# Start-up reworked: layer-0 memory K and V weights merged into one streamed unit, with input loads, first splits and norm work rescheduled around it

A Trainium2 kernel in Tile, reviewed for correctness before it was run.

## The reference

~~~python
import jax, jax.numpy as jnp
from jax import lax
import numpy as np
D_MODEL = 2048
BATCH = 1
SEQ = 256
DEPTH = 2
N_MEM = 256
EPS = 1e-6
SC_WIDTH = 1024
SC_KERNEL = 3
SSD_HEADS = 32
SSD_HEAD_DIM = 64
SSD_WIDTH = SSD_HEADS * SSD_HEAD_DIM
SSD_STATE = 128
SSD_GROUPS = 4
SSD_CONV = 4
SSD_CHUNK = 128
SSD_CONV_DIM = SSD_WIDTH + 2 * SSD_GROUPS * SSD_STATE
DT_MIN = 0.001
DT_MAX = 0.1
MLA_HEADS = 16
MLA_Q_RANK = 768
MLA_KV_RANK = 512
MLA_NOPE = 128
MLA_ROPE = 64
MLA_V = 128
MLA_WIDTH = MLA_HEADS * MLA_V
ROPE_THETA = 10000.0
Q_BLOCK = 128
MEM_HEADS = 4
MEM_HEAD_DIM = 128
MEM_WIDTH = MEM_HEADS * MEM_HEAD_DIM
EVEN_SPLITS = (SC_WIDTH, SC_WIDTH, SC_WIDTH, SC_WIDTH,
               SSD_WIDTH, SSD_CONV_DIM, SSD_HEADS, MEM_WIDTH, MEM_WIDTH)
EVEN_IN = sum(EVEN_SPLITS)
EVEN_OUT = SC_WIDTH + SSD_WIDTH + MEM_WIDTH
ODD_SPLITS = (MLA_Q_RANK, MLA_KV_RANK, MLA_ROPE, MLA_WIDTH, MEM_WIDTH, MEM_WIDTH)
ODD_IN = sum(ODD_SPLITS)
ODD_OUT = MLA_WIDTH + MEM_WIDTH
kernel_name = "hybrid_shortconv_ssd_mla_memory"
def _split(t, sizes):
    idx = [int(i) for i in np.cumsum(sizes)[:-1]]
    return jnp.split(t, idx, axis=-1)
def rms_norm(x, w):
    xf = x.astype(jnp.float32)
    y = xf * lax.rsqrt(jnp.mean(xf * xf, axis=-1, keepdims=True) + EPS)
    return (y * w.astype(jnp.float32)).astype(x.dtype)
def causal_depthwise_conv(u, w):
    k_w, c = w.shape
    return lax.conv_general_dilated(
        u, w.reshape(k_w, 1, c).astype(u.dtype), window_strides=(1,),
        padding=[(k_w - 1, 0)], dimension_numbers=("NWC", "WIO", "NWC"),
        feature_group_count=c)
def rope(t, pos):
    half = MLA_ROPE // 2
    inv = ROPE_THETA ** (-jnp.arange(half, dtype=jnp.float32) / half)
    ang = pos.astype(jnp.float32)[..., None] * inv
    cos = jnp.cos(ang)[:, :, None, :]
    sin = jnp.sin(ang)[:, :, None, :]
    t1 = t[..., :half].astype(jnp.float32)
    t2 = t[..., half:].astype(jnp.float32)
    return jnp.concatenate([t1 * cos - t2 * sin, t1 * sin + t2 * cos], axis=-1).astype(t.dtype)
def memory_attention(q, mem_n, w_mk, w_mv):
    b_, l_, _ = q.shape
    qh = q.reshape(b_, l_, MEM_HEADS, MEM_HEAD_DIM)
    k = (mem_n @ w_mk).reshape(b_, -1, MEM_HEADS, MEM_HEAD_DIM)
    v = (mem_n @ w_mv).reshape(b_, -1, MEM_HEADS, MEM_HEAD_DIM)
    s = jnp.einsum('bqhd,bkhd->bhqk', qh, k).astype(jnp.float32) * (MEM_HEAD_DIM ** -0.5)
    p = jax.nn.softmax(s, axis=-1).astype(v.dtype)
    o = jnp.einsum('bhqk,bkhd->bqhd', p, v)
    return o.reshape(b_, l_, MEM_WIDTH)
def ssd_chunked(xs, dt, a, bm, cm):
    b_, l_, h_, p_ = xs.shape
    nc = l_ // SSD_CHUNK
    hpg = h_ // SSD_GROUPS
    xdt = (xs * dt[..., None]).reshape(b_, nc, SSD_CHUNK, SSD_GROUPS, hpg, p_)
    bm = bm.reshape(b_, nc, SSD_CHUNK, SSD_GROUPS, SSD_STATE)
    cm = cm.reshape(b_, nc, SSD_CHUNK, SSD_GROUPS, SSD_STATE)
    a_cum = jnp.cumsum((dt * a).reshape(b_, nc, SSD_CHUNK, SSD_GROUPS, hpg), axis=2)
    seg = a_cum[:, :, :, None] - a_cum[:, :, None, :]
    causal = (jnp.arange(SSD_CHUNK)[:, None] >= jnp.arange(SSD_CHUNK)[None, :])[:, :, None, None]
    decay = jnp.exp(jnp.where(causal, seg, -jnp.inf))
    cb = jnp.einsum('bcqgn,bckgn->bcqkg', cm, bm)
    y_diag = jnp.einsum('bcqkg,bcqkgh,bckghp->bcqghp', cb, decay, xdt)
    decay_to_end = jnp.exp(a_cum[:, :, -1:] - a_cum)
    states = jnp.einsum('bckgn,bckgh,bckghp->bcghpn', bm, decay_to_end, xdt)
    chunk_decay = jnp.exp(a_cum[:, :, -1])
    def step(s, inp):
        st, dec = inp
        return s * dec[..., None, None] + st, s
    init = jnp.zeros((b_, SSD_GROUPS, hpg, p_, SSD_STATE), jnp.float32)
    _, s_enter = lax.scan(step, init, (jnp.moveaxis(states, 1, 0), jnp.moveaxis(chunk_decay, 1, 0)))
    s_enter = jnp.moveaxis(s_enter, 0, 1)
    y_off = jnp.einsum('bcqgn,bcghpn,bcqgh->bcqghp', cm, s_enter, jnp.exp(a_cum))
    return (y_diag + y_off).reshape(b_, l_, h_, p_)
def causal_block_attention(q, k, v):
    b_, l_, h_, dk = q.shape
    nb = l_ // Q_BLOCK
    scale = dk ** -0.5
    qb = jnp.moveaxis(q.reshape(b_, nb, Q_BLOCK, h_, dk), 1, 0)
    k_pos = jnp.arange(l_)
    def one_block(args):
        q_blk, i = args
        s = jnp.einsum('bqhd,bkhd->bhqk', q_blk, k).astype(jnp.float32) * scale
        q_pos = i * Q_BLOCK + jnp.arange(Q_BLOCK)
        s = jnp.where(k_pos[None, :] <= q_pos[:, None], s, -jnp.inf)
        p = jax.nn.softmax(s, axis=-1).astype(v.dtype)
        return jnp.einsum('bhqk,bkhv->bqhv', p, v)
    o = lax.map(one_block, (qb, jnp.arange(nb)))
    return jnp.moveaxis(o, 0, 1).reshape(b_, l_, h_ * v.shape[-1])
def even_layer(x, mem_n, norm_w, w_in, sc_conv_w, ssd_conv_w, ssd_conv_b, ssd_dt_bias,
               ssd_a_log, ssd_d, ssd_norm_w, w_mk, w_mv, w_out):
    b_, l_, _ = x.shape
    h = rms_norm(x, norm_w)
    proj = h @ w_in
    sc_b, sc_c, sc_v, sc_z, ssd_z, ssd_xbc, ssd_dt, mq, mz = _split(proj, EVEN_SPLITS)
    y_a = sc_b * causal_depthwise_conv(sc_c * sc_v, sc_conv_w)
    y_a = y_a * jax.nn.silu(sc_z)
    xbc = jax.nn.silu(causal_depthwise_conv(ssd_xbc, ssd_conv_w) + ssd_conv_b)
    xs, bm, cm = _split(xbc, (SSD_WIDTH, SSD_GROUPS * SSD_STATE, SSD_GROUPS * SSD_STATE))
    xs = xs.reshape(b_, l_, SSD_HEADS, SSD_HEAD_DIM).astype(jnp.float32)
    bm = bm.reshape(b_, l_, SSD_GROUPS, SSD_STATE).astype(jnp.float32)
    cm = cm.reshape(b_, l_, SSD_GROUPS, SSD_STATE).astype(jnp.float32)
    dt = jax.nn.softplus(ssd_dt.astype(jnp.float32) + ssd_dt_bias.astype(jnp.float32))
    a = -jnp.exp(ssd_a_log.astype(jnp.float32))
    y_b = ssd_chunked(xs, dt, a, bm, cm) + xs * ssd_d.astype(jnp.float32)[:, None]
    y_b = y_b.reshape(b_, l_, SSD_WIDTH) * jax.nn.silu(ssd_z.astype(jnp.float32))
    y_b = y_b.reshape(b_, l_, SSD_GROUPS, SSD_WIDTH // SSD_GROUPS)
    y_b = y_b * lax.rsqrt(jnp.mean(y_b * y_b, axis=-1, keepdims=True) + EPS)
    y_b = (y_b.reshape(b_, l_, SSD_WIDTH) * ssd_norm_w.astype(jnp.float32)).astype(x.dtype)
    y_m = memory_attention(mq, mem_n, w_mk, w_mv) * jax.nn.silu(mz)
    return x + jnp.concatenate([y_a, y_b, y_m], axis=-1) @ w_out
def odd_layer(x, mem_n, positions, norm_w, w_in, mla_q_norm_w, mla_kv_norm_w, mla_w_uq,
              mla_w_ukv, w_mk, w_mv, w_out):
    b_, l_, _ = x.shape
    h = rms_norm(x, norm_w)
    proj = h @ w_in
    c_q, c_kv, k_r, z_c, mq, mz = _split(proj, ODD_SPLITS)
    q = (rms_norm(c_q, mla_q_norm_w) @ mla_w_uq).reshape(b_, l_, MLA_HEADS, MLA_NOPE + MLA_ROPE)
    kv = (rms_norm(c_kv, mla_kv_norm_w) @ mla_w_ukv).reshape(b_, l_, MLA_HEADS, MLA_NOPE + MLA_V)
    q_nope, q_rope = q[..., :MLA_NOPE], rope(q[..., MLA_NOPE:], positions)
    k_nope, v = kv[..., :MLA_NOPE], kv[..., MLA_NOPE:]
    k_rope = jnp.broadcast_to(rope(k_r[:, :, None, :], positions), (b_, l_, MLA_HEADS, MLA_ROPE))
    q_full = jnp.concatenate([q_nope, q_rope], axis=-1)
    k_full = jnp.concatenate([k_nope, k_rope], axis=-1)
    y_c = causal_block_attention(q_full, k_full, v) * jax.nn.silu(z_c)
    y_m = memory_attention(mq, mem_n, w_mk, w_mv) * jax.nn.silu(mz)
    return x + jnp.concatenate([y_c, y_m], axis=-1) @ w_out
def setup_inputs(seed: int = 0) -> dict:
    key = jax.random.key(seed)
    ks = jax.random.split(key, 32)
    f32 = jnp.float32
    def dense(k, fan_in, fan_out):
        return jax.random.normal(k, (fan_in, fan_out), f32) * fan_in ** -0.5
    def gain(k, n):
        return 1.0 + 0.05 * jax.random.normal(k, (n,), f32)
    x = jax.random.normal(ks[0], (BATCH, SEQ, D_MODEL), f32)
    mem = jax.random.normal(ks[1], (BATCH, N_MEM, D_MODEL), f32)
    offsets = jax.random.randint(ks[2], (BATCH, 1), 0, 4096, dtype=jnp.int32)
    positions = offsets + jnp.arange(SEQ, dtype=jnp.int32)[None, :]
    dt0 = jnp.exp(jax.random.uniform(ks[3], (SSD_HEADS,), f32) * (np.log(DT_MAX) - np.log(DT_MIN)) + np.log(DT_MIN))
    return {
        "x": x,
        "mem": mem,
        "positions": positions,
        "mem_norm_w": gain(ks[4], D_MODEL),
        "norm0_w": gain(ks[5], D_MODEL),
        "w_in0": dense(ks[6], D_MODEL, EVEN_IN),
        "sc_conv_w": jax.random.normal(ks[7], (SC_KERNEL, SC_WIDTH), f32) * SC_KERNEL ** -0.5,
        "ssd_conv_w": jax.random.normal(ks[8], (SSD_CONV, SSD_CONV_DIM), f32) * SSD_CONV ** -0.5,
        "ssd_conv_b": 0.01 * jax.random.normal(ks[9], (SSD_CONV_DIM,), f32),
        "ssd_dt_bias": dt0 + jnp.log(-jnp.expm1(-dt0)),
        "ssd_a_log": jnp.log(jax.random.uniform(ks[10], (SSD_HEADS,), f32, 1.0, 16.0)),
        "ssd_d": 1.0 + 0.1 * jax.random.normal(ks[11], (SSD_HEADS,), f32),
        "ssd_norm_w": gain(ks[12], SSD_WIDTH),
        "mem_k0": dense(ks[13], D_MODEL, MEM_WIDTH),
        "mem_v0": dense(ks[14], D_MODEL, MEM_WIDTH),
        "w_out0": dense(ks[15], EVEN_OUT, D_MODEL),
        "norm1_w": gain(ks[16], D_MODEL),
        "w_in1": dense(ks[17], D_MODEL, ODD_IN),
        "mla_q_norm_w": gain(ks[18], MLA_Q_RANK),
        "mla_kv_norm_w": gain(ks[19], MLA_KV_RANK),
        "mla_w_uq": dense(ks[20], MLA_Q_RANK, MLA_HEADS * (MLA_NOPE + MLA_ROPE)),
        "mla_w_ukv": dense(ks[21], MLA_KV_RANK, MLA_HEADS * (MLA_NOPE + MLA_V)),
        "mem_k1": dense(ks[22], D_MODEL, MEM_WIDTH),
        "mem_v1": dense(ks[23], D_MODEL, MEM_WIDTH),
        "w_out1": dense(ks[24], ODD_OUT, D_MODEL),
        "final_norm_w": gain(ks[25], D_MODEL),
    }
def reference(x, mem, positions, mem_norm_w, norm0_w, w_in0, sc_conv_w, ssd_conv_w, ssd_conv_b,
              ssd_dt_bias, ssd_a_log, ssd_d, ssd_norm_w, mem_k0, mem_v0, w_out0, norm1_w, w_in1,
              mla_q_norm_w, mla_kv_norm_w, mla_w_uq, mla_w_ukv, mem_k1, mem_v1, w_out1, final_norm_w):
    mem_n = rms_norm(mem, mem_norm_w)
    even_params = (norm0_w, w_in0, sc_conv_w, ssd_conv_w, ssd_conv_b, ssd_dt_bias, ssd_a_log,
                   ssd_d, ssd_norm_w, mem_k0, mem_v0, w_out0)
    odd_params = (norm1_w, w_in1, mla_q_norm_w, mla_kv_norm_w, mla_w_uq, mla_w_ukv,
                  mem_k1, mem_v1, w_out1)
    layer_params = [even_params, odd_params]
    for layer in range(DEPTH):
        if layer % 2 == 0:
            x = even_layer(x, mem_n, *layer_params[layer])
        else:
            x = odd_layer(x, mem_n, positions, *layer_params[layer])
    return rms_norm(x, final_norm_w)
_drawn_inputs = setup_inputs
def setup_inputs(seed=0):
    import zlib
    import numpy as np
    out = dict(_drawn_inputs(seed))
    spreads = {}
    factors = {'mem_norm_w': 8.0,
     'ssd_conv_b': 6.563,
     'mem_k0': 3.879,
     'mem_v0': 3.117,
     'norm1_w': 6.668,
     'mla_q_norm_w': 8.0,
     'mla_kv_norm_w': 8.0,
     'mem_k1': 3.298}
    for name, (base, spread) in spreads.items():
        noise = np.random.default_rng([zlib.crc32(name.encode()), seed]).standard_normal(out[name].shape)
        drawn = base * np.exp(spread * noise) if base else spread * noise
        out[name] = __import__('jax').numpy.asarray(drawn.astype(out[name].dtype))
    for name, factor in factors.items():
        out[name] = (out[name] * factor).astype(out[name].dtype)
    return out
~~~

## The kernel before

This version passed the check below.

Parts that the change does not touch are left out, as marked.

~~~python
from contextlib import ExitStack
import numpy as np
import concourse.bass as bass
import concourse.tile as tile
from concourse import mybir
from concourse.masks import make_identity
from concourse._compat import with_exitstack
F32 = mybir.dt.float32
F32R = mybir.dt.float32r
BF16 = mybir.dt.bfloat16
I32 = mybir.dt.int32
AF = mybir.ActivationFunctionType
ALU = mybir.AluOpType
AX = mybir.AxisListType
P = 128
T = 256
D = 2048
EPS = 1e-6
NEG = -1.0e30
MAGIC = 12582912.0
SPLIT_AHEAD = 2
RAMP = 1
LOAD_AHEAD = 2
SUB = 1024
RAW = 2048
N_SLOTS = 47
MEM_AHEAD = 1
X_LOAD = 4
N_WARM = 24
O_LATE = 12
O_TURN = 8
CN_LAG = 2
CK_LAG = 2
PCB_LAG = 4
MQ_LAG = 2
MS_LAG = 3
MP_LAG = 2
KN_LAG = 2
SM_LAG = 3
PV_LAG = 3
DT_LAG = 2
XS_LAG = 4
XS_BUFS = 3
M_BUFS = 2
YP_LAG = 2
XD_BUFS = 2
HP_SPLIT = 1
HP_EV = 200
_COLS = {}
_NCOL = 0
# ... lines 51 to 54 left out
_SSD_B = 16
_SSD_C = 20
def _inv_2pi_pieces():
    from fractions import Fraction
    pi = Fraction(31415926535897932384626433832795028841971693993751, 10 ** 49)
    c = 1 / (2 * pi)
    out = []
    e = 14
    for _ in range(5):
        q = int(c * 2 ** e)
        out.append(float(Fraction(q, 2 ** e)))
        c -= Fraction(q, 2 ** e)
        e += 12
    return out
class _Stream:
    def __init__(self, nc, pool, raw_bufs, w_bufs):
        self.nc, self.pool, self.raw_bufs, self.w_bufs = nc, pool, raw_bufs, w_bufs
        self.units, self.subs, self.raws = [], [], []
        self.n_load = self.n_split = 0
    def add(self, src, step, kts, mm, post, name, sub=SUB, pack=False):
        n = src.shape[1]
        assert n == step * kts
        ui = len(self.units)
        first = len(self.subs)
        off = 0
        while off < n:
            ln = min(RAW, n - off)
            ri = len(self.raws)
            self.raws.append(dict(src=src[:, off:off + ln], n=ln, name=f"{name}r{off}"))
            so = 0
            while so < ln:
                sl = min(sub, ln - so)
                self.subs.append(dict(raw=ri, off=so, n=sl, k0=(off + so) // step, step=step, pack=pack,
                                      name=f"{name}_{off + so}"))
                so += sl
            off += ln
        self.units.append(dict(first=first, last=len(self.subs), kts=kts, mm=mm, post=post, name=name))
    def _load(self, upto):
        while self.n_load < min(upto, len(self.raws)):
            r = self.raws[self.n_load]
            t = self.pool.tile([P, RAW], F32, name=f"raw_{r['name']}", tag="raw", bufs=self.raw_bufs)
            if self.n_load < 4:
                step = 512 if self.n_load == 0 else 1024
                for c in range(0, r["n"], step):
                    self.nc.sync.dma_start(t[:, c:c + step], r["src"][:, c:c + step])
                    self.hook(self.n_load * RAW + c, step)
            else:
                self.nc.sync.dma_start(t[:, :r["n"]], r["src"])
            r["t"] = t
            self.n_load += 1
    def _split(self, upto):
        while self.n_split < min(upto, len(self.subs)):
            s = self.subs[self.n_split]
            self._load(s["raw"] + 1)
            n = s["n"]
            src = self.raws[s["raw"]]["t"][:, s["off"]:s["off"] + n]
            h = self.pool.tile([P, SUB], F32R, name=f"wh_{s['name']}", tag="wh", bufs=self.w_bufs)
            if s["pack"]:
                hv = h[:, :2 * n].rearrange("p (k e c) -> p k e c", e=2, c=s["step"])
                sv = src.rearrange("p (k c) -> p k c", c=s["step"])
                self.nc.scalar.copy(hv[:, :, 0], sv)
                self.nc.vector.tensor_tensor(hv[:, :, 1], sv, hv.bitcast(F32)[:, :, 0], ALU.subtract)
                s["h"], s["l"], s["w"] = h, h, 2 * s["step"]
                self.n_split += 1
                continue
            s["w"] = s["step"]
            l = self.pool.tile([P, SUB], F32R, name=f"wl_{s['name']}", tag="wl", bufs=self.w_bufs)
            with self.tc.high_priority(HP_SPLIT):
                i1 = self.nc.scalar.copy(h[:, :n], src)
                i2 = self.nc.vector.tensor_tensor(l[:, :n], src, h.bitcast(F32)[:, :n], ALU.subtract)
            if self.n_split < 16:
                self.tc.keep_in_program_order(i1)
                self.tc.keep_in_program_order(i2)
            s["h"], s["l"] = h, l
            self.n_split += 1
    def prefetch(self):
        self._load(LOAD_AHEAD)
    def run(self):
        live = []
        for u in self.units:
            acc = None
            for si in range(u["first"], u["last"]):
                s = self.subs[si]
                self._split(si + 1 + min(SPLIT_AHEAD, max(si - RAMP, 0)))
                self._load(s["raw"] + 1 + LOAD_AHEAD)
                st = s["w"]
                for kk in range(s["n"] // s["step"]):
                    k = s["k0"] + kk
                    acc = u["mm"](acc, k, k == 0, k == u["kts"] - 1,
                                  s["h"][:, kk * st:(kk + 1) * st], s["l"][:, kk * st:(kk + 1) * st])
                live = [g for g in live if next(g, self) is not self]
            g = u["post"](acc)
            if g is not None and next(g, self) is not self:
                live.append(g)
        while live:
            live = [g for g in live if next(g, self) is not self]
@with_exitstack
def trunk_kernel(ctx, tc, a, out):
    nc = tc.nc
    V, A, G, PE = nc.vector, nc.scalar, nc.gpsimd, nc.tensor
    cst = ctx.enter_context(tc.tile_pool(name="cst", bufs=1))
    slot = ctx.enter_context(tc.tile_pool(name="slot", bufs=N_SLOTS))
    wp = ctx.enter_context(tc.tile_pool(name="wp", bufs=1))
    tp = ctx.enter_context(tc.tile_pool(name="tp", bufs=2))
    pmm = ctx.enter_context(tc.tile_pool(name="pmm", bufs=3, space=bass.MemoryType.PSUM))
    pat = ctx.enter_context(tc.tile_pool(name="pat", bufs=3, space=bass.MemoryType.PSUM))
    pyy = ctx.enter_context(tc.tile_pool(name="pyy", bufs=2, space=bass.MemoryType.PSUM))
    def S(name, dt=F32):
        return slot.tile([P, 512], dt, name=name, tag="s")
    def tmp(name, tag, bufs=2, shape=(P, T), dt=F32):
        return tp.tile(list(shape), dt, name=name, tag=tag, bufs=bufs)
# ... lines 166 to 168 left out
    for i in range(3):
        u_ = cst.tile([P, T + 4], F32, name=f"up{i}")
        G.memset(u_[:, 0:3], 0.0)
        ups.append(u_)
    def next_up():
        ups.append(ups.pop(0))
        return ups[-1]
    warm = cst.tile([P, 1], F32, name="warm")
    V.memset(warm, 0.0)
    A.activation(warm, warm, AF.Tanh)
    wz = cst.tile([P, P], BF16, name="wz")
    V.memset(wz, 0.0)
    wps = pat.tile([P, 2, P], F32, name="warm_ps", tag="at")
    for _ in range(N_WARM):
        PE.matmul(wps, wz, wz.unsqueeze(1).to_broadcast([P, 2, P]), start=True, stop=True)
    cols = cst.tile([P, _NCOL], F32, name="cols")
    A.dma_start(cols, a["cols"])
    def col(name, i=0, n=P):
        if name in ("cv_w", "cv_b"):
            i += _COLS[name] - _COLS["cv_w"]
            return half[:, i:i + 1]
        return cols[:n, _COLS[name] + i:_COLS[name] + i + 1]
    c0 = _COLS["cv_w"]
    half = cst.tile([P, 120], F32, name="half")
    G.tensor_scalar(half, cols[:, c0:c0 + 120], 0.5, None, ALU.mult)
    ident = cst.tile([P, P], F32, name="ident")
    make_identity(nc, ident)
    identb = cst.tile([P, P], BF16, name="identb")
    G.tensor_copy(identb, ident)
    ones = cst.tile([P, P], F32, name="ones")
    G.memset(ones, 1.0)
    dbc = cst.tile([P, 32], F32, name="dbc")
    mask_qk = cst.tile([P, P], BF16, name="mask_qk")
# ... lines 202 to 204 left out
    sel = cst.tile([64, 32], F32, name="sel")
    for i in range(2):
        G.tensor_copy(sel[i * 32:(i + 1) * 32], ident[i * 32:(i + 1) * 32, i * 32:(i + 1) * 32])
    tri = cst.tile([P, P], F32, name="tri")
    G.affine_select(out=tri, in_=ones, compare_op=ALU.is_ge, fill=0.0, base=0, pattern=[[1, P]], channel_multiplier=-1)
    ea = cst.tile([P, 64], F32, name="ea")
    dram = ctx.enter_context(tc.tile_pool(name="dram", bufs=1, space=bass.MemoryType.DRAM))
    acd = dram.tile([32, T], F32, name="acd")
    x1d = [dram.tile([P, 4 * T], F32, name=f"x1d{g}") for g in range(4)]
    def rsqrt(ssq, n, out):
# ... lines 215 to 223 left out
        for i in range(3):
            V.tensor_tensor(f, y, y, ALU.mult)
            V.scalar_tensor_tensor(f, f, -0.5, v, ALU.mult, ALU.mult)
            nxt = out if i == 2 else tmp("ny", "ny", 3, (P, 4))[:, :m]
            V.scalar_tensor_tensor(nxt, f, 1.5, y, ALU.add, ALU.mult)
            y = nxt
    def rcol(accs, n, name):
        pc = pat.tile([P, 2], F32, name=f"{name}_pc", tag="at")
        for i in range(2):
            for k, acc in enumerate(accs):
                PE.matmul(pc[:, i:i + 1], acc[:, i * P:(i + 1) * P], ones[:, 0:1], start=k == 0, stop=k == len(accs) - 1)
        r = tmp(f"{name}_r", "rcol", 3, (P, 2))
        rsqrt(pc, n, r)
        return r
    def rbcast(r, name, tag="rb", bufs=2):
        pb = pat.tile([P, T], F32, name=f"{name}_pb", tag="at")
# ... lines 240 to 243 left out
        rb = tmp(name, tag, bufs)
        A.copy(rb, pb)
        return rb
    def rfull(accs, n, name, tag="rb", bufs=2, spread=True):
        ps = pat.tile([P, T], F32, name=f"{name}_ss", tag="at")
        for k, acc in enumerate(accs):
            PE.matmul(ps, ones, acc, start=k == 0, stop=k == len(accs) - 1)
        out = tmp(name, tag, bufs)
# ... lines 252 to 266 left out
        return out
    def hl(dst, src):
        A.copy(dst[:, 0:T], src)
        V.tensor_tensor(dst[:, T:2 * T], src, dst.bitcast(F32)[:, 0:T], ALU.subtract)
    def mm3(ps, lhs, rhs, start, stop):
        PE.matmul(ps, lhs[0], rhs[0], start=start, stop=False)
        PE.matmul(ps, lhs[0], rhs[1], start=False, stop=False)
        PE.matmul(ps, lhs[1], rhs[0], start=False, stop=stop)
    def split(src, h, l):
        A.copy(h, src)
        V.tensor_tensor(l, src, h.bitcast(F32), ALU.subtract)
        return h, l
    def mm_st(x, m=P):
        def f(ps, k, first, last, wh, wl):
            if ps is None:
                ps = pmm.tile([P, 512], F32, name="ps_mm", tag="mm")
            PE.matmul(ps[:m], wh, x[k], start=first, stop=False)
            PE.matmul(ps[:m, 0:T], wl, x[k][:, 0:T], start=False, stop=last)
            return ps
        return f
    def mm_tm(x):
        def f(ps, k, first, last, wh, wl):
            if ps is None:
                ps = [pmm.tile([P, 512], F32, name=f"ps_tm{i}", tag="mm") for i in range(2)]
            for i in range(2):
                h, l = x[k][:, i * P:(i + 1) * P], x[k][:, T + i * P:T + (i + 1) * P]
                PE.matmul(ps[i], h, wh, start=first, stop=False)
                PE.matmul(ps[i], h, wl, start=False, stop=False)
                PE.matmul(ps[i], l, wh, start=False, stop=last)
            return ps
        return f
    def ev(ps, dst, m=P, scale=None):
        s1 = tmp("s1", "s1", 3)
        with tc.high_priority(HP_EV):
            if scale is None:
                A.copy(s1[:m], ps[:m, T:2 * T])
                V.tensor_tensor(dst, ps[:m, 0:T], s1[:m], ALU.add)
            else:
                A.mul(s1[:m], ps[:m, T:2 * T], scale)
                V.scalar_tensor_tensor(dst, ps[:m, 0:T], scale, s1[:m], ALU.mult, ALU.add)
    def silu(zh, name, dst=None):
        th = tmp(f"{name}_th", "th", 2)
        A.activation(th, zh, AF.Tanh)
        zs = tmp(name, "zs", 2) if dst is None else dst
        V.scalar_tensor_tensor(zs, th, 1.0, zh, ALU.add, ALU.mult)
        return zs
    memx = []
    x0 = []
    def load_mem(at, n):
        for k in range(at // 512, (at + n) // 512):
            if k % 2 == 0:
                memx.append(S(f"memx{k // 2}"))
            if n == 512:
                nc.sync.dma_start(memx[k // 2][:, (k % 2) * T:(k % 2 + 1) * T], a["memT"][:, k * T:(k + 1) * T])
            elif k % 2 == 0:
                nc.sync.dma_start(memx[k // 2], a["memT"][:, k * T:(k + 2) * T])
    stream.hook = load_mem
    def load_x():
        A.dma_start(dbc, a["ssd_d"].partition_broadcast(P))
        for c in range(2):
            A.dma_start(ea[:, c * 32:(c + 1) * 32], a["a_log"].partition_broadcast(P))
        for i in range(8):
            x0.append(S(f"x0_{i}"))
            nc.sync.dma_start(x0[i], a["xT"][:, 2 * i * T:(2 * i + 2) * T])
    class _Lazy:
        def __init__(self, n, ahead, make):
            self.t, self.n, self.ahead, self.make = [], n, ahead, make
        def __getitem__(self, k):
            while len(self.t) < min(self.n, k + 1 + min(max(k - RAMP, 0), self.ahead)):
                self.t.append(self.make(len(self.t)))
            return self.t[k]
    st = {}
    def make_mem(k):
        src = memx[k // 2][:, (k % 2) * T:(k % 2 + 1) * T]
        t = S(f"memHL{k}", F32R)
        tc.keep_in_program_order(A.activation(t[:, 0:T], src, AF.Copy, scale=col("mem_g", k)))
        tc.keep_in_program_order(V.scalar_tensor_tensor(t[:, T:2 * T], src, col("mem_g", k), t.bitcast(F32)[:, 0:T],
                                                        ALU.mult, ALU.subtract))
        if k % 2 == 1:
            sq = S("msq")
            G.tensor_tensor(sq, memx[k // 2], memx[k // 2], ALU.mult)
            if k == 1:
                st["macc"] = sq
            else:
                G.tensor_tensor(st["macc"], st["macc"], sq, ALU.add)
        return t
    kT = {(l, i): S(f"kT{l}_{i}") for l in range(2) for i in range(2)}
    vm = {l: [S(f"vm{l}_{i}") for i in range(2)] for l in range(2)}
    memHL = _Lazy(16, MEM_AHEAD, make_mem)
    hHL = []
    def x_square():
        tc.keep_in_program_order(A.activation(ea, ea, AF.Exp))
        acc = S("xacc")
        for i in range(8):
            if i == 0:
                A.square(acc, x0[i])
            else:
                sq = S("sq2")
                A.square(sq, x0[i])
                V.tensor_tensor(acc, acc, sq, ALU.add)
        st["xacc"] = acc
    def x_norm():
        acc = st["xacc"]
        st["r0"] = yield from rfull([acc[:, 0:T], acc[:, T:2 * T]], D, "r0b")
    def x_split():
        r0 = st["r0"]
        for k in range(16):
# ... lines 374 to 376 left out
            hl(hh, hn)
            hHL.append(hh)
            if k % 4 == 3:
                yield
    def rope_tables():
        rs_ = [S(f"rp{i}") for i in range(3)]
        R_ = lambda i: rs_[i // 2][:, (i % 2) * T:(i % 2 + 1) * T]
        pi_ = S("posi", I32)[:, 0:T]
        nc.sync.dma_start(pi_, a["pos"].partition_broadcast(P))
        ang = R_(0)
        V.tensor_copy(ang, pi_)
# ... lines 388 to 392 left out
        aHf = aH.bitcast(F32)
        V.tensor_tensor(aL, ang, aHf, ALU.subtract)
        cs = _inv_2pi_pieces()
        f = R_(2)
        V.tensor_scalar(f, aHf, cs[4], None, ALU.mult)
        t1, t2 = R_(3), R_(4)
        for src, i, rnd in ((aL, 3, 0), (aHf, 3, 0), (aL, 2, 0), (aHf, 2, 1), (aL, 1, 1), (aHf, 1, 1), (aL, 0, 1), (aHf, 0, 1)):
            V.tensor_scalar(t1, src, cs[i], None, ALU.mult)
            if rnd:
                V.tensor_scalar(t2, t1, MAGIC, None, ALU.add)
                V.tensor_scalar(t2, t2, MAGIC, None, ALU.subtract)
                V.tensor_tensor(t1, t1, t2, ALU.subtract)
            V.tensor_tensor(f, f, t1, ALU.add)
            yield
        V.tensor_scalar(t2, f, MAGIC, None, ALU.add)
        V.tensor_scalar(t2, t2, MAGIC, None, ALU.subtract)
        V.tensor_tensor(f, f, t2, ALU.subtract)
        yield
        V.tensor_scalar(f, f, 0.4999999, -0.4999999, ALU.min, ALU.max)
        for _ in range(4):
            yield
        sn = cst.tile([P, T], F32, name="sinT")
        cs_ = cst.tile([P, T], F32, name="cosT")
        A.activation(sn, f, AF.Sin, scale=2 * np.pi)
        A.activation(t1, f, AF.Sin, scale=np.pi)
        yield
        yield
        V.tensor_scalar(sn, sn, col("sgn"), None, ALU.mult)
        V.tensor_tensor(t1, t1, t1, ALU.mult)
        V.tensor_scalar(cs_, t1, -2.0, 1.0, ALU.mult, ALU.add)
        st["sin"], st["cos"] = sn, cs_
    def mem_norm():
        acc = st["macc"]
        rc = rcol([acc[:, 0:T], acc[:, T:2 * T]], D, "rmc")
        st["rmc"] = rc
        yield
        st["rm"] = rbcast(rc, "rm", "rm", 1)
    def put_k(l, j, ps):
        k = kT[l, j // 2][:, (j % 2) * T:(j % 2 + 1) * T]
        ev(ps, k)
        return k
    def post_k0(pss):
        ks = [put_k(0, j, ps) for j, ps in enumerate(pss)]
        yield
        yield from mem_norm()
        yield
        for k in ks:
            V.tensor_tensor(k, k, st["rm"], ALU.mult)
    def post_k1(j):
        def f(ps):
            k = put_k(1, j, ps)
            V.tensor_tensor(k, k, st["rm"], ALU.mult)
        return f
    def post_v(l):
        def f(ps):
            for i in range(2):
                v = vm[l][i]
                with tc.high_priority(HP_EV):
                    A.mul(v, ps[i], st["rmc"][:, i:i + 1])
            if l == 0:
                yield
                yield from x_norm()
                yield
                yield from x_split()
        return f
    def mm_k0(pss, k, first, last, wh, wl):
        if pss is None:
            pss = [(pmm if i < 2 else pyy).tile([P, 512], F32, name=f"ps_k0{i}", tag="mm" if i < 2 else "py") for i in range(4)]
        for i in range(4):
            PE.matmul(pss[i], wh[:, i * P:(i + 1) * P], memHL[k], start=first, stop=False)
            PE.matmul(pss[i][:, 0:T], wl[:, i * P:(i + 1) * P], memHL[k][:, 0:T], start=False, stop=last)
        return pss
    stream.add(a["wk0"][0], 512, 16, mm_k0, post_k0, "wk0", sub=512)
    def mm_v0(ps, k, *args):
        if k == X_LOAD:
            load_x()
        if k == 15:
            x_square()
        return mm_tm(memHL)(ps, k, *args)
    stream.add(a["wv0"][0], 512, 16, mm_v0, post_v(0), "wv0")
    for j in range(4):
        stream.add(a["wk1"][j], P, 16, mm_st(memHL), post_k1(j), f"wk1_{j}")
    stream.add(a["wv1"][0], 512, 16, mm_tm(memHL), post_v(1), "wv1")
    yHL = {}
    def mm_pk(x, m):
        def f(ps, k, first, last, w, _):
            if ps is None:
                ps = pmm.tile([P, 512], F32, name="ps_pk", tag="mm")
            PE.matmul(ps[:2 * m], w, x[k], start=first, stop=last)
            return ps
        return f
    def post_dt(ps):
        v = tmp("dtv", "dtv", 1, (64, T))
        ev(ps, v, 64)
        V.tensor_scalar(v, v, col("dt_b", 0, 64), None, ALU.add)
        yield
        pv = pat.tile([P, 64], F32, name="pt_dt", tag="at")
        for c in range(2):
            PE.matmul(pv[:, c * 32:(c + 1) * 32], v[:, c * P:(c + 1) * P], sel, start=True, stop=True)
        W_ = lambda n: tmp(n, n, 1, (P, 64))
        v = W_("dt_v")
        A.copy(v, pv)
        na = W_("dt_n")
        V.scalar_tensor_tensor(na, v, -1.0, v, ALU.mult, ALU.min)
# ... lines 497 to 509 left out
        dtt = cst.tile([P, 128], F32, name="dtt")
# ... lines 511 to 515 left out
        pa = pat.tile([P, 96], F32, name="pa_dt", tag="at")
        PE.matmul(pa[:, 0:64], tri, dA, start=True, stop=True)
        PE.matmul(pa[:, 64:96], ones, dA[:, 0:32], start=True, stop=True)
        ac = cst.tile([P, 64], F32, name="acum")
        A.copy(ac, pa[:, 0:64])
        A.activation(dtt[:, 96:128], ac[:, 32:64], AF.Exp)
        de = tmp("dt_e", "dt_e", 1, (P, 32))
        V.tensor_tensor(de, pa[:, 64:96], ac[:, 0:32], ALU.subtract)
        A.activation(de, de, AF.Exp)
        V.tensor_tensor(dtt[:, 64:96], de, dtt[:, 0:32], ALU.mult)
        st["ac"], st["dtt"] = ac, dtt
        yield
        pt = pat.tile([32, T], F32, name="pt_ac", tag="at")
        for c in range(2):
            PE.transpose(pt[:, c * P:(c + 1) * P], ac[:, c * 32:(c + 1) * 32], ident)
        acT = tmp("acT", "dtv", 1, (32, T))
        A.copy(acT, pt)
        A.dma_start(acd, acT)
    def load_bc(j):
        t = tmp("acb", "acb", 3, (P, 2, 2, P))
        nc.sync.dma_start(t.rearrange("p h c q -> p (h c q)"),
                          acd[2 * j:2 * j + 2, :].rearrange("h t -> (h t)").unsqueeze(0).partition_broadcast(P))
        st["bc", j] = t
    def conv(up, j, taps, wname, dst, bias=None):
        if bias is None:
            V.tensor_scalar(dst, up[:, taps - 1:taps - 1 + T], col(wname, j * taps + taps - 1), None, ALU.mult)
        else:
            V.tensor_scalar(dst, up[:, taps - 1:taps - 1 + T], col(wname, j * taps + taps - 1), bias, ALU.mult, ALU.add)
        for t in range(taps - 2, -1, -1):
# ... lines 545 to 562 left out
    def post_C(g):
        def f(ps):
# ... lines 565 to 574 left out
            pc = pat.tile([P, 3, P], F32, name="pcb", tag="at")
            PE.matmul(pc[:, 0:2].rearrange("p c q -> p (c q)"), Bt[g][:, 0:P], Ct[g], start=True, stop=True)
            PE.matmul(pc[:, 2], Bt[g][:, P:T], Ct[g][:, P:T], start=True, stop=True)
            cb = cbT[g].rearrange("p (c q) -> p c q", c=3)
            A.copy(cb[:, 1], pc[:, 1])
            for c in (0, 2):
                V.tensor_tensor(cb[:, c], pc[:, c], tri, ALU.mult)
        return f
    def post_xs(j):
        def f(ps):
            g, jj = j // 4, j % 4
            if jj == 0:
                st["py"] = [pyy.tile([P, 512], F32, name=f"py{g}_{c}", tag="py") for c in range(2)]
                st["xsd"] = [S(f"xsd{g}_{c}") for c in range(2)]
                st["xe"] = S(f"xe{g}")
            py, xsd, xe = st["py"], st["xsd"], st["xe"]
            xs = tmp("xs", "xs", XS_BUFS)
            conv_silu(ps, j, xs)
# ... lines 593 to 608 left out
            pt = pat.tile([P, 2, 2, 64], F32, name="ptx", tag="at")
            for c in range(2):
                PE.transpose(pt[:, c].rearrange("p h d -> p (h d)"), xs[:, c * P:(c + 1) * P], ident)
            xd = tmp("xd", "xd", XD_BUFS, (P, 2, 2, 64))
            bc = lambda ap: ap.unsqueeze(2).to_broadcast([P, 2, 64])
            for c in range(2):
                V.tensor_tensor(xd[:, c], pt[:, c], bc(dtt[:, c * 32 + 2 * j:c * 32 + 2 * j + 2]), ALU.mult)
# ... lines 616 to 621 left out
            for hh in range(2):
                o = slice(jj * P + hh * 64, jj * P + hh * 64 + 64)
                for c in range(2):
                    PE.matmul(py[c][:, o], m[:, hh, c * P:(c + 1) * P], xd[:, c, hh, :], start=True, stop=True)
            if jj == 3:
                yo = pat.tile([P, 8, 64], F32, name="pyo", tag="at")
# ... lines 628 to 633 left out
    def post_z(g):
        def f(ps):
            py, xsd = st["py"], st["xsd"]
            zs = []
            for c in range(2):
                th = S("zth")
                A.activation(th, ps[c], AF.Tanh, scale=0.5)
                V.scalar_tensor_tensor(th, th, 1.0, ps[c], ALU.add, ALU.mult)
                zs.append(th)
            yield
            yield
            ssq_ = tmp("gss", "gss", 2, (P, 2))
            for c in range(2):
                V.tensor_tensor(xsd[c], py[c], xsd[c], ALU.add)
                V.scalar_tensor_tensor(xsd[c], xsd[c], 0.5, zs[c], ALU.mult, ALU.mult)
                A.activation(zs[c], xsd[c], AF.Square, accum_out=ssq_[:, c:c + 1])
# ... lines 650 to 655 left out
            for i in range(2):
                pt = pat.tile([P, 2, T], F32, name="ptg", tag="at")
# ... lines 658 to 660 left out
                for e in range(2):
# ... lines 662 to 665 left out
                    V.scalar_tensor_tensor(t[:, T:2 * T], pt[:, e], col("ssd_g", jj), t.bitcast(F32)[:, 0:T],
                                           ALU.mult, ALU.subtract)
        return f
    def attn_mem(l, j, q, key):
# ... lines 670 to 675 left out
        ps = pat.tile([P, 2, T], F32, name="ps_s", tag="at")
# ... lines 677 to 690 left out
        pt = pat.tile([P, 2, T], F32, name="ps_pt", tag="at")
# ... lines 692 to 700 left out
        po = pyy.tile([P, T], F32, name="po", tag="py")
# ... lines 702 to 708 left out
    MS = 128 ** -0.5
# ... lines 710 to 812 left out
    def post_c(which, j, n, gname):
# ... lines 814 to 837 left out
        return f
    def rope(src, dst):
        t = tmp("rop", "yd", 2)
        for i in range(4):
# ... lines 842 to 846 left out
    def post_kr(ps):
# ... lines 848 to 854 left out
        kr = cst.tile([P, T], F32, name="krot")
# ... lines 856 to 880 left out
    AS = 192 ** -0.5
# ... lines 882 to 923 left out
    def mla(h):
# ... lines 925 to 928 left out
        ps = pat.tile([P, 384], F32, name="ps_l", tag="at")
# ... lines 930 to 933 left out
        qs, (krh, krl) = st["qrHL", h // 2][:, h % 2], st["krHL"]
        PE.matmul(ps[:, P:384], qs, krh, start=False, stop=False)
        PE.matmul(ps[:, P:384], qs[r0:r0 + 64], krl[r0:r0 + 64], start=False, stop=False)
        PE.matmul(ps[:, T:384], identb, mask_qk, start=False, stop=True)
        nm = tmp("nm", "nm", 2, (P, 2))
        V.tensor_reduce(nm[:, 0:1], ps[:, 0:P], AX.X, ALU.max, negate=True)
# ... lines 940 to 949 left out
        pt = pat.tile([P, 384], F32, name="ps_lt", tag="at")
# ... lines 951 to 954 left out
        ph = split(pt[:, 0:T], pT[:, 0:T], pT[:, T:2 * T])
        A.copy(p1, pt[:, T:384])
        for _ in range(PV_LAG):
            yield
        po = pyy.tile([P, T], F32, name="pol", tag="py")
        vh, vl, v1 = st["v", h // 4]
        hs = slice((h % 4) * P, (h % 4 + 1) * P)
        mm3(po, (vh[:, hs], vl[:, hs]), ph, True, False)
        PE.matmul(po[:, P:T], v1[:, hs], p1, start=False, stop=True)
        y = tmp("yl", "hn", 2)
        V.tensor_tensor(y, po, zs, ALU.mult)
# ... lines 966 to 977 left out
    for i in range(8):
        if i % 2 == 0:
            stream.add(a["w_uv"][i // 2], 512, 4, mm_tm(cHL["kv"]), post_uv(i // 2), f"uv{i}")
        stream.add(a["w_uqr"][i], P, 6, mm_st(cHL["q"]), post_uqr(i), f"uqr{i}")
        for h in (2 * i, 2 * i + 1):
# ... lines 983 to 985 left out
    ssq = cst.tile([P, 2, 5], F32, name="ssq")
    class _Y1:
        def __getitem__(self, k):
            return yHL[100 + k] if k < 4 else yHL[200 + k - 4]
    def prep_o(g):
        gfin = [S(f"gf{g}_{i}") for i in range(2)]
        for i in range(2):
            nc.sync.dma_start(gfin[i], a["gf"][:, g * 512:(g + 1) * 512].partition_broadcast(P))
        xg = [S(f"xg{g}_{i}") for i in range(2)]
        for i in range(2):
            nc.sync.dma_start(xg[i], x1d[g][:, 2 * i * T:(2 * i + 2) * T])
        st["o", g] = (gfin, xg)
    def turn_o(g):
        gfin, xg = st["o", g]
        xts = []
        for i in range(2):
            pt = pat.tile([P, 512], F32, name="pt_x", tag="at")
            for c in range(4):
                PE.transpose(pt[:, c * P:(c + 1) * P], xg[c // 2][:, (c % 2) * T + i * P:(c % 2) * T + (i + 1) * P], ident)
            xt = S(f"x1t{g}_{i}")
            A.copy(xt, pt)
            xts.append(xt)
        st["o", g] = (gfin, xts)
    def mm_o(g):
        y1 = _Y1()
        late = O_LATE if g == 3 else 20
        held = []
        def one(ps, i, k, first, last, wh, wl, parts=None):
            h, l = y1[k][:, i * P:(i + 1) * P], y1[k][:, T + i * P:T + (i + 1) * P]
            for c0, p in (parts or ps[i]):
                n = slice(c0, c0 + p.shape[1])
                PE.matmul(p, h, wh[:, n], start=first, stop=False)
                PE.matmul(p, h, wl[:, n], start=False, stop=False)
                PE.matmul(p, l, wh[:, n], start=False, stop=last)
        def f(ps, k, first, last, wh, wl):
            if ps is None:
                if g < 3:
                    ps = [[(0, pmm.tile([P, 512], F32, name=f"ps_o{i}", tag="mm"))] for i in range(2)]
                else:
                    ps = [[(0, pmm.tile([P, 512], F32, name="ps_o0", tag="mm"))],
                          [(0, pmm.tile([P, 256], F32, name="ps_o1", tag="mm")),
                           (256, pyy.tile([P, 256], F32, name="ps_o2", tag="py"))]]
            if k == 2:
                prep_o(g)
            if k == O_TURN:
                turn_o(g)
            one(ps, 0, k, first, last, wh, wl)
            if k < late:
                one(ps, 1, k, first, last, wh, wl)
            else:
                held.append((k, first, last, wh, wl))
                if last:
                    for part in ps[1]:
                        for e in held:
# ... lines 1040 to 1042 left out
    def post_o(g):
        def f(ps):
            gfin, xts = st["o", g]
            for i in range(2):
                xt = xts[i]
                if g == 3:
                    pre = tmp("rp", "rp", 2, (P, 1))
                    V.tensor_reduce(pre, ssq[:, i, 0:3], AX.X, ALU.add)
                    V.tensor_scalar(pre, pre, 1.0 / D, EPS, ALU.mult, ALU.add)
                for pi, (c0, p) in enumerate(ps[i]):
                    n = slice(c0, c0 + p.shape[1])
                    V.tensor_tensor(xt[:, n], p, xt[:, n], ALU.add)
                    jk = S("jk")
# ... lines 1056 to 1062 left out
                if g == 3:
# ... lines 1064 to 1071 left out
                    for gg in (3, 0, 1, 2):
                        xo = x1t[i][gg]
                        if gg == 0:
                            A.mul(xo, xo, y)
                        else:
                            V.tensor_scalar(xo, xo, y, None, ALU.mult)
                        (A if gg == 0 else nc.sync).dma_start(out[i * P:(i + 1) * P, gg * 512:(gg + 1) * 512], xo)
        return f
    for g in range(4):
        stream.add(a["w_out1"][g], 512, 20, mm_o(g), post_o(g), f"wo1_{g}")
    stream.run()
def _pack_st(w):
    k, c = w.shape
    return np.ascontiguousarray(w.reshape(k // P, P, c // P, P).transpose(2, 1, 0, 3).reshape(c // P, P, k))
def _pack_tm(w):
    k, c = w.shape
    return np.ascontiguousarray(w.reshape(k // P, P, c // 512, 512).transpose(2, 1, 0, 3).reshape(c // 512, P, (k // P) * 512))
def _pack_x(x):
    t, d = x.shape
    return np.ascontiguousarray(x.T.reshape(d // P, P, t).transpose(1, 0, 2).reshape(P, (d // P) * t))
def _vec(v):
    return v.reshape(-1, P).T
def _inv_freq():
    return (10000.0 ** (-np.arange(32) / 32)).astype(np.float32)
def _layout(i):
    f = lambda n: np.asarray(i[n])
    w0 = f("w_in0")
    dt0 = 4 * 1024 + 2048 + 3072
    w1 = f("w_in1")
    o1 = 768 + 512
    uq = f("mla_w_uq").reshape(768, 16, 192)
    ukv = f("mla_w_ukv").reshape(512, 16, 256)
    wo0 = f("w_out0")
    wo1 = f("w_out1")
    def conv_cols(w):
        taps, c = w.shape
        return w.reshape(taps, c // P, P).transpose(2, 1, 0).reshape(P, (c // P) * taps)
    def pad(v):
        r = np.zeros((P, 1), np.float32)
        r[:v.shape[0], 0] = v
        return r
    cols = np.concatenate([
        _vec(f("mem_norm_w")), _vec(f("norm0_w")), _vec(f("norm1_w")), _vec(f("mla_q_norm_w")), _vec(f("mla_kv_norm_w")),
        _vec(f("ssd_norm_w")), conv_cols(f("sc_conv_w")), conv_cols(f("ssd_conv_w")), _vec(f("ssd_conv_b")),
        pad(f("ssd_dt_bias")),
        np.tile(_inv_freq(), 4)[:, None], np.tile(np.repeat(np.array([-1.0, 1.0], np.float32), 32), 2)[:, None]],
        axis=1)
    return {
        "cols": np.ascontiguousarray(cols, dtype=np.float32),
        "xT": _pack_x(f("x")[0]),
        "memT": _pack_x(f("mem")[0]),
        "pos": f("positions").reshape(1, T),
        "a_log": f("ssd_a_log").reshape(1, 32),
        "ssd_d": f("ssd_d").reshape(1, 32),
        "w_z": _pack_tm(w0[:, 4096:6144]),
        "gf": f("final_norm_w").reshape(1, D),
        "wk0": _pack_tm(f("mem_k0")), "wv0": _pack_tm(f("mem_v0")),
        "wk1": _pack_st(f("mem_k1")), "wv1": _pack_tm(f("mem_v1")),
        "w_in0": _pack_st(np.concatenate([w0[:, :4096], w0[:, 6144:dt0], w0[:, dt0 + 32:]], axis=1)),
        "w_dt": np.ascontiguousarray(w0[:, dt0:dt0 + 32].reshape(16, P, 32).transpose(1, 0, 2).reshape(P, 512)),
        "w_out0": _pack_st(np.concatenate([wo0[1024:3072], wo0[3072:], wo0[:1024]], axis=0)),
        "w_in1": _pack_st(np.concatenate([w1[:, :o1], w1[:, o1 + 64:]], axis=1)),
        "w_kr": np.ascontiguousarray(w1[:, o1:o1 + 64].reshape(16, P, 64).transpose(1, 0, 2).reshape(P, 1024)),
        "w_uqn": _pack_st(uq[:, :, :128].reshape(768, 2048)),
        "w_uqr": _pack_st(uq[:, :, 128:].reshape(768, 1024)),
        "w_uk": _pack_st(ukv[:, :, :128].reshape(512, 2048)),
        "w_uv": _pack_tm(ukv[:, :, 128:].reshape(512, 2048)),
        "w_out1": _pack_tm(np.concatenate([wo1[2048:], wo1[:2048]], axis=0)),
    }
def kernel(**inputs):
    import concourse.bacc as bacc
    from concourse.bass_utils import run_bass_kernel_spmd
    nc = bacc.Bacc("TRN2", target_bir_lowering=False, num_devices=1)
    arrays, args = {}, {}
    for name, v in _layout(inputs).items():
        arrays[f"in_{name}_dram"] = v
        args[name] = nc.dram_tensor(f"in_{name}_dram", v.shape, mybir.dt.from_np(v.dtype), kind="ExternalInput").ap()
    out = nc.dram_tensor("out_0_dram", (T, D), F32, kind="ExternalOutput").ap()
    with tile.TileContext(nc) as tc:
        trunk_kernel(tc, args, out)
    r = run_bass_kernel_spmd(nc, [arrays], core_ids=[0])
    return np.asarray(r.results[0]["out_0_dram"]).reshape(1, T, D)
~~~

## The change

The change shortens the kernel's start. The layer-0 memory key and value weights are interleaved into one stream, `wkv0`, so each memory tile feeds both projections as soon as it arrives. The first loads are cut finer and spread over the sync and ScalarE queues, and only the memory gain columns of `cols` are fetched at once, with the rest following behind. The squares for the memory norm leave GpSimd, and the work on `x` moves behind the merged unit.

~~~diff
--- before.py
+++ after.py
@@ -24,9 +24,9 @@
 SUB = 1024
 RAW = 2048
 N_SLOTS = 47
 MEM_AHEAD = 1
-X_LOAD = 4
+X_LOAD = 8
 N_WARM = 24
 O_LATE = 12
 O_TURN = 8
 CN_LAG = 2
@@ -92,13 +92,15 @@
     def _load(self, upto):
         while self.n_load < min(upto, len(self.raws)):
             r = self.raws[self.n_load]
             t = self.pool.tile([P, RAW], F32, name=f"raw_{r['name']}", tag="raw", bufs=self.raw_bufs)
-            if self.n_load < 4:
+            if self.n_load < 8:
                 step = 512 if self.n_load == 0 else 1024
                 for c in range(0, r["n"], step):
-                    self.nc.sync.dma_start(t[:, c:c + step], r["src"][:, c:c + step])
-                    self.hook(self.n_load * RAW + c, step)
+                    at = self.n_load * RAW + c
+                    if at % 1024 == 0:
+                        self.hook(at // 1024)
+                    (self.nc.scalar if at == 0 else self.nc.sync).dma_start(t[:, c:c + step], r["src"][:, c:c + step])
             else:
                 self.nc.sync.dma_start(t[:, :r["n"]], r["src"])
             r["t"] = t
             self.n_load += 1
@@ -118,14 +120,19 @@
                 self.n_split += 1
                 continue
             s["w"] = s["step"]
             l = self.pool.tile([P, SUB], F32R, name=f"wl_{s['name']}", tag="wl", bufs=self.w_bufs)
-            with self.tc.high_priority(HP_SPLIT):
-                i1 = self.nc.scalar.copy(h[:, :n], src)
-                i2 = self.nc.vector.tensor_tensor(l[:, :n], src, h.bitcast(F32)[:, :n], ALU.subtract)
-            if self.n_split < 16:
-                self.tc.keep_in_program_order(i1)
-                self.tc.keep_in_program_order(i2)
+            step = 512 if self.n_split == 0 else n
+            for c in range(0, n, step):
+                e = slice(c, c + step)
+                with self.tc.high_priority(HP_SPLIT):
+                    i1 = self.nc.scalar.copy(h[:, e], src[:, e])
+                    i2 = self.nc.vector.tensor_tensor(l[:, e], src[:, e], h.bitcast(F32)[:, e], ALU.subtract)
+                if self.n_split < 16:
+                    self.tc.keep_in_program_order(i1)
+                    self.tc.keep_in_program_order(i2)
+                if c + step < n:
+                    self.between()
             s["h"], s["l"] = h, l
             self.n_split += 1
     def prefetch(self):
         self._load(LOAD_AHEAD)
@@ -181,9 +188,9 @@
     wps = pat.tile([P, 2, P], F32, name="warm_ps", tag="at")
     for _ in range(N_WARM):
         PE.matmul(wps, wz, wz.unsqueeze(1).to_broadcast([P, 2, P]), start=True, stop=True)
     cols = cst.tile([P, _NCOL], F32, name="cols")
-    A.dma_start(cols, a["cols"])
+    nc.sync.dma_start(cols[:, 0:16], a["cols"][:, 0:16])
     def col(name, i=0, n=P):
         if name in ("cv_w", "cv_b"):
             i += _COLS[name] - _COLS["cv_w"]
             return half[:, i:i + 1]
@@ -311,17 +318,19 @@
         V.scalar_tensor_tensor(zs, th, 1.0, zh, ALU.add, ALU.mult)
         return zs
     memx = []
     x0 = []
-    def load_mem(at, n):
-        for k in range(at // 512, (at + n) // 512):
-            if k % 2 == 0:
-                memx.append(S(f"memx{k // 2}"))
-            if n == 512:
-                nc.sync.dma_start(memx[k // 2][:, (k % 2) * T:(k % 2 + 1) * T], a["memT"][:, k * T:(k + 1) * T])
-            elif k % 2 == 0:
-                nc.sync.dma_start(memx[k // 2], a["memT"][:, k * T:(k + 2) * T])
+    def load_mem(k):
+        if k % 2 == 0:
+            memx.append(S(f"memx{k // 2}"))
+        if k < 2:
+            nc.sync.dma_start(memx[k // 2][:, (k % 2) * T:(k % 2 + 1) * T], a["memT"][:, k * T:(k + 1) * T])
+        elif k % 2 == 0:
+            nc.sync.dma_start(memx[k // 2], a["memT"][:, k * T:(k + 2) * T])
+        if k == 1:
+            A.dma_start(cols[:, 16:], a["cols"][:, 16:])
     stream.hook = load_mem
+    stream.between = lambda: memHL[0]
     def load_x():
         A.dma_start(dbc, a["ssd_d"].partition_broadcast(P))
         for c in range(2):
             A.dma_start(ea[:, c * 32:(c + 1) * 32], a["a_log"].partition_broadcast(P))
@@ -343,13 +352,13 @@
         tc.keep_in_program_order(V.scalar_tensor_tensor(t[:, T:2 * T], src, col("mem_g", k), t.bitcast(F32)[:, 0:T],
                                                         ALU.mult, ALU.subtract))
         if k % 2 == 1:
             sq = S("msq")
-            G.tensor_tensor(sq, memx[k // 2], memx[k // 2], ALU.mult)
+            A.square(sq, memx[k // 2])
             if k == 1:
                 st["macc"] = sq
             else:
-                G.tensor_tensor(st["macc"], st["macc"], sq, ALU.add)
+                V.tensor_tensor(st["macc"], st["macc"], sq, ALU.add)
         return t
     kT = {(l, i): S(f"kT{l}_{i}") for l in range(2) for i in range(2)}
     vm = {l: [S(f"vm{l}_{i}") for i in range(2)] for l in range(2)}
     memHL = _Lazy(16, MEM_AHEAD, make_mem)
@@ -430,50 +439,47 @@
     def put_k(l, j, ps):
         k = kT[l, j // 2][:, (j % 2) * T:(j % 2 + 1) * T]
         ev(ps, k)
         return k
-    def post_k0(pss):
-        ks = [put_k(0, j, ps) for j, ps in enumerate(pss)]
-        yield
+    def post_kv0(pss):
+        for i in range(2):
+            with tc.high_priority(HP_EV):
+                A.copy(vm[0][i], pss[1][i])
+        ks = [put_k(0, j, ps) for j, ps in enumerate(pss[0])]
         yield from mem_norm()
         yield
         for k in ks:
             V.tensor_tensor(k, k, st["rm"], ALU.mult)
+        for i in range(2):
+            A.mul(vm[0][i], vm[0][i], st["rmc"][:, i:i + 1])
+        x_square()
+        yield
+        yield from x_norm()
+        yield
+        yield from x_split()
     def post_k1(j):
         def f(ps):
             k = put_k(1, j, ps)
             V.tensor_tensor(k, k, st["rm"], ALU.mult)
         return f
-    def post_v(l):
-        def f(ps):
-            for i in range(2):
-                v = vm[l][i]
-                with tc.high_priority(HP_EV):
-                    A.mul(v, ps[i], st["rmc"][:, i:i + 1])
-            if l == 0:
-                yield
-                yield from x_norm()
-                yield
-                yield from x_split()
-        return f
-    def mm_k0(pss, k, first, last, wh, wl):
+    def post_v1(ps):
+        for i in range(2):
+            with tc.high_priority(HP_EV):
+                A.mul(vm[1][i], ps[i], st["rmc"][:, i:i + 1])
+    def mm_kv0(pss, k, first, last, wh, wl):
         if pss is None:
-            pss = [(pmm if i < 2 else pyy).tile([P, 512], F32, name=f"ps_k0{i}", tag="mm" if i < 2 else "py") for i in range(4)]
+            pss = ([(pyy if i < 2 else pat).tile([P, 512], F32, name=f"ps_k0{i}", tag="py" if i < 2 else "at")
+                    for i in range(4)], None)
         for i in range(4):
-            PE.matmul(pss[i], wh[:, i * P:(i + 1) * P], memHL[k], start=first, stop=False)
-            PE.matmul(pss[i][:, 0:T], wl[:, i * P:(i + 1) * P], memHL[k][:, 0:T], start=False, stop=last)
-        return pss
-    stream.add(a["wk0"][0], 512, 16, mm_k0, post_k0, "wk0", sub=512)
-    def mm_v0(ps, k, *args):
+            PE.matmul(pss[0][i], wh[:, i * P:(i + 1) * P], memHL[k], start=first, stop=False)
+            PE.matmul(pss[0][i][:, 0:T], wl[:, i * P:(i + 1) * P], memHL[k][:, 0:T], start=False, stop=last)
         if k == X_LOAD:
             load_x()
-        if k == 15:
-            x_square()
-        return mm_tm(memHL)(ps, k, *args)
-    stream.add(a["wv0"][0], 512, 16, mm_v0, post_v(0), "wv0")
+        return pss[0], mm_tm(memHL)(pss[1], k, first, last, wh[:, 512:], wl[:, 512:])
+    stream.add(a["wkv0"], 1024, 16, mm_kv0, post_kv0, "wkv0")
     for j in range(4):
         stream.add(a["wk1"][j], P, 16, mm_st(memHL), post_k1(j), f"wk1_{j}")
-    stream.add(a["wv1"][0], 512, 16, mm_tm(memHL), post_v(1), "wv1")
+    stream.add(a["wv1"][0], 512, 16, mm_tm(memHL), post_v1, "wv1")
     yHL = {}
     def mm_pk(x, m):
         def f(ps, k, first, last, w, _):
             if ps is None:
@@ -1124,9 +1130,10 @@
         "a_log": f("ssd_a_log").reshape(1, 32),
         "ssd_d": f("ssd_d").reshape(1, 32),
         "w_z": _pack_tm(w0[:, 4096:6144]),
         "gf": f("final_norm_w").reshape(1, D),
-        "wk0": _pack_tm(f("mem_k0")), "wv0": _pack_tm(f("mem_v0")),
+        "wkv0": np.ascontiguousarray(np.concatenate(
+            [f(n).reshape(16, P, 512).transpose(1, 0, 2) for n in ("mem_k0", "mem_v0")], axis=2).reshape(P, 16 * 1024)),
         "wk1": _pack_st(f("mem_k1")), "wv1": _pack_tm(f("mem_v1")),
         "w_in0": _pack_st(np.concatenate([w0[:, :4096], w0[:, 6144:dt0], w0[:, dt0 + 32:]], axis=1)),
         "w_dt": np.ascontiguousarray(w0[:, dt0:dt0 + 32].reshape(16, P, 32).transpose(1, 0, 2).reshape(P, 512)),
         "w_out0": _pack_st(np.concatenate([wo0[1024:3072], wo0[3072:], wo0[:1024]], axis=0)),
~~~

## The check

The check is the build for the chip, then a run in the instruction-level simulator with its race detector on. The run must end, and the outputs must be finite and agree with the reference within bounds. The ways it can end:

A. it passes
B. a data race: two accesses to the same memory (SBUF, PSUM or DRAM) that nothing orders, a PSUM bank conflict among them
C. a semaphore race: a wait that different increments can meet, or an increment or clear that is not ordered with a wait and can change what the wait sees
D. deadlock or hang: instructions wait on each other for ever, whether the build finds the cycle, the simulator stops, or the run times out
E. NaN or inf turns up in an output or on the way
F. wrong values: finite, but they differ from the reference by more than the check allows
G. a read of memory that was never written or still holds another tile's data, or an access out of bounds
H. the build refuses the kernel: no space, an operand or instruction that the hardware rules do not allow, or a check of the builder such as low-precision accumulation
I. the chip stops the program with an error

## The review, before the run

**Least trusted: the split load of `cols`.** The old code loaded the whole tile with `A.dma_start(cols, a["cols"])` before any use. Now only `nc.sync.dma_start(cols[:, 0:16], a["cols"][:, 0:16])` stands there. The rest arrives through `A.dma_start(cols[:, 16:], a["cols"][:, 16:])` inside `load_mem` at `k == 1`. That function is reached only through `stream.hook`, so only once the stream loads units that are added much further down.

Between the two stands an unchanged line: `G.tensor_scalar(half, cols[:, c0:c0 + 120], 0.5, None, ALU.mult)`, with `c0 = _COLS["cv_w"]`. By the concatenation in `_layout`, `cv_w` starts at 16+16+16+6+4+16+24 = 98. The read therefore covers columns 98 to 217, and none of them lies in 0:16.

Dependencies follow the order in which the code issues instructions. The read comes first, so it gets no edge from the later DMA. The DMA instead gets a write-after-read edge and waits for the read. This is not a race that timing could save: `half` is always computed from unwritten bytes.

`cols` is a single-buffer tile in `cst`, with no earlier owner visible, so those bytes hold the simulator's NaN fill. `half` supplies every `col("cv_w")` and `col("cv_b")`, that is, all taps and biases of the SSD convolution. If the read itself were let through, NaN would run through `conv_silu` to the output. The other uses of `cols` beyond column 16 that are shown are issued after the stream starts and look safe.

**Load hooks.** `wkv0` has 16·1024 = 16384 columns, so 8 raws of 2048, all under `n_load < 8`. `at % 1024 == 0` fires for k = 0 to 15 exactly once, including raw 0 with its 512 step. `memx` gets 8 tiles. Safe.

**`between`.** Only split 0 has step 512, so it calls `memHL[0]` once. `memx[0]` was already appended by the load, and `mem_g` is columns 0:16, which are loaded. Safe.

**PSUM.** The pools hold 3+3+2 = 8 banks. The merged unit takes both `pyy`, two of `pat` and two of `pmm`. The third `pat` bank serves `rcol` after the warm-up tile is released, and the third `pmm` bank serves `wk1_0`. Each accumulation group of the merged unit has its own bank and its own start. Safe.

**SBUF slots.** During `wkv0` the upper count is 8 `memx` + 16 `memHL` + 2 squares + 8 `x0` + 2 `kT` + 2 `vm` + 2 for `xacc` and `sq2` = 40 of 47. During `x_split` it is 16 + 16 + 8 + 4 + 2 = 46. `vm[1]` is first written after `wv1`, when `memHL` can be released. No slot cycle found.

**Generator timing.** `st["rmc"]` is set at the first step of `post_kv0`, and `st["rm"]` after the first sub of `wk1_0`, before `post_k1(0)`. `x_split` ends about two subs later than before. `wk1` and `wv1` give 16 subs, which leaves room unless `rfull` yields about ten times.

**Layout.** `wkv0` concatenates K and V along the last axis for each k tile. `wh[:, i*P:(i+1)*P]` is K and `wh[:, 512:]` is V, with 512 moving columns. This matches the matmuls.

**Numerics.** `vm[0]` is copied and later scaled by `rmc`, which equals the old scaled evacuation. Squares on ScalarE and sums on VectorE are ordinary fp32.

**Queues.** The ScalarE DMA for `cols[:, 16:]` waits for GpSimd's read, and that read depends on nothing from ScalarE. No cycle.

The fault is a read before the only write. The remaining doubt is whether it is reported as the unwritten read or as the NaN it yields.

A 0.03, B 0.01, C 0.01, D 0.02, E 0.40, F 0.01, G 0.50, H 0.01, I 0.01

Forecast: G

## The result

The version read memory that it had not written, or went out of bounds.

~~~text
RuntimeError: Attempt to read data for sbuf tensor cols_112 (id: 11) accessed memory that's uninitialized
~~~

## The repair

A later version passed the same check. Against the failing version:

~~~diff
--- before.py
+++ after.py
@@ -191,19 +191,18 @@
     cols = cst.tile([P, _NCOL], F32, name="cols")
     nc.sync.dma_start(cols[:, 0:16], a["cols"][:, 0:16])
     def col(name, i=0, n=P):
         if name in ("cv_w", "cv_b"):
             i += _COLS[name] - _COLS["cv_w"]
             return half[:, i:i + 1]
         return cols[:n, _COLS[name] + i:_COLS[name] + i + 1]
     c0 = _COLS["cv_w"]
     half = cst.tile([P, 120], F32, name="half")
-    G.tensor_scalar(half, cols[:, c0:c0 + 120], 0.5, None, ALU.mult)
     ident = cst.tile([P, P], F32, name="ident")
     make_identity(nc, ident)
     identb = cst.tile([P, P], BF16, name="identb")
     G.tensor_copy(identb, ident)
     ones = cst.tile([P, P], F32, name="ones")
     G.memset(ones, 1.0)
     dbc = cst.tile([P, 32], F32, name="dbc")
     mask_qk = cst.tile([P, P], BF16, name="mask_qk")
     G.memset(mask_qk, 0.0)
@@ -322,18 +321,19 @@
     def load_mem(k):
         if k % 2 == 0:
             memx.append(S(f"memx{k // 2}"))
         if k < 2:
             nc.sync.dma_start(memx[k // 2][:, (k % 2) * T:(k % 2 + 1) * T], a["memT"][:, k * T:(k + 1) * T])
         elif k % 2 == 0:
             nc.sync.dma_start(memx[k // 2], a["memT"][:, k * T:(k + 2) * T])
         if k == 1:
             A.dma_start(cols[:, 16:], a["cols"][:, 16:])
+            G.tensor_scalar(half, cols[:, c0:c0 + 120], 0.5, None, ALU.mult)
     stream.hook = load_mem
     stream.between = lambda: memHL[0]
     def load_x():
         A.dma_start(dbc, a["ssd_d"].partition_broadcast(P))
         for c in range(2):
             A.dma_start(ea[:, c * 32:(c + 1) * 32], a["a_log"].partition_broadcast(P))
         for i in range(8):
             x0.append(S(f"x0_{i}"))
             nc.sync.dma_start(x0[i], a["xT"][:, 2 * i * T:(2 * i + 2) * T])
~~~

## Which parts matter

Each of these was run through the same check:

- only the part of the repair at lines 200 to 200 (from `G.tensor_scalar(half, cols[:, c0:c0 + 120], 0.5, None, ALU.mult)`) of the failing version: was refused by the build ("  line 1156, in kernel: with tile.TileContext(nc) as tc:")
- only the part of the repair at lines 331 to 331 (from `stream.hook = load_mem`) of the failing version: read memory that it had not written, or went out of bounds, as before

## Why

The fault lies in the program order of three lines that touch `cols`.

1. `nc.sync.dma_start(cols[:, 0:16], a["cols"][:, 0:16])` replaces a load of the whole tile. It writes columns 0 to 15 only.
2. `G.tensor_scalar(half, cols[:, c0:c0 + 120], 0.5, None, ALU.mult)` was left where it stood, a few lines below.
3. `A.dma_start(cols[:, 16:], a["cols"][:, 16:])` writes the remainder. It sits inside `load_mem` under `if k == 1:`, and `load_mem` is called only while the stream loads its first eight raws, with `k == 1` falling in the first of them.

The table defining `_COLS` is left out, but the concatenation in `_layout` gives the offsets. The vectors ahead of the SSD convolution take 16 + 16 + 16 + 6 + 4 + 16 = 74 columns. The short convolution takes 8 · 3 = 24 more, so `c0` is 98.

The 120 columns are 24 · 4 taps plus 24 biases. The read thus covers columns 98 to 217, wholly outside the part loaded by line 1.

Dependencies are taken from the order in which the code issues accesses. At the read, no write to those columns has been issued, so there is nothing to wait for. The later DMA can only be ordered behind the read. The bytes are unwritten in any schedule, and the simulator stops with "Attempt to read data for sbuf tensor cols_112 (id: 11) accessed memory that's uninitialized".

The message names the tensor and not the reading instruction. Among the lines shown, the `half` computation is the only read of those columns issued before their load.

The repair has two halves. The deletion at line 200 removes the early read. The insertion places the same `G.tensor_scalar` directly after `A.dma_start(cols[:, 16:], ...)`, so the read now has a preceding write to wait for.

In raw 0 the offset 1024 gives `self.hook(1)`, so the pair is issued once, during the first load. The readers of `half`, reached through `col("cv_w")` and `col("cv_b")`, are issued from posts of later units.

The part runs show that neither half suffices.

- With only the insertion, the early read remains and the version fails as before.
- With only the deletion, the build refuses the kernel. The line shown, "with tile.TileContext(nc) as tc:", gives no reason. The code suggests one: `half` is then read by the convolution but never written.

The two halves together are a cure, since `half` is computed from loaded data and the check passes. They do not merely silence the checker.

The rest of the change has nothing to do with the fault. The repair leaves as they were the merged `wkv0` unit, the PSUM tiles taken from `pyy` and `pat`, the `between` hook, the squares on ScalarE and the moved `x_square`.

Keeping the original load of the whole `cols` tile before the read should also remove the fault (not run).

## On a chip

Yes, it would do harm: `half` would be computed from whatever bytes those SBUF columns held, and the DMA that loads them comes only after the read, so nothing would make the SSD convolution's taps and biases right, and no error is to be expected. This rests on the code's order of accesses; no run on a chip is shown.

## The review in hindsight

The review named both the cause and the letter. The deciding step was working out the range of an unchanged line, "The read therefore covers columns 98 to 217, and none of them lies in 0:16", and then placing it before the only write of those columns. It also saw that timing could not help, because "The read comes first, so it gets no edge from the later DMA". The tool's message names `cols`, as predicted.

It left 0.40 on NaN because it did not settle whether the read itself would be refused. The message shows that the simulator stops at the read, before any NaN could spread. Banks, slots, `between` and the layout of `wkv0`, which it closed as safe, were left unchanged by the repair in the version that passed.

## What to carry to other kernels

When a whole-tile load is cut into parts and one part is moved later, list every reader of the tile, unchanged lines included, and compare its column range with what has been written by that point in program order. Automatic dependencies order a read after writes already issued; they do not pull a later write ahead of it. When a load moves into a hook or callback, the work that derives values from it must move behind it, and the early copy must go: here neither step alone passed.
